# A change to a kernel

A Trainium2 kernel in raw Bass. Each change is traced through the code before it is run; then its result is given, and at the end why.

## The inputs

From the reference program:

~~~python
D_MODEL = 1024
BATCH = 1
SEQ = 512
DEPTH = 2
GRID_W = 64
CTX_LEN = 256
HEAD_DIM = 64
N_GROUPS = 4
MIX_WIDTH = D_MODEL
GROUP_WIDTH = MIX_WIDTH // N_GROUPS
GROUP_HEADS = GROUP_WIDTH // HEAD_DIM
Q_BLOCK = 128
ROPE_THETA = 10000.0
NORM_EPS = 1e-6
NEG_INF = -1e30
GQA_KV_HEADS = 2
MLA_Q_RANK = D_MODEL // 4
MLA_KV_RANK = D_MODEL // 8
MLA_NOPE_DIM = 64
MLA_ROPE_DIM = 32
MLA_V_DIM = GROUP_WIDTH // GROUP_HEADS
RWKV_DECAY_LORA = 64
RWKV_ICLR_LORA = 64
RWKV_GATE_LORA = 160
RWKV_GN_EPS = 64e-5
SWA_KV_HEADS = 2
WINDOW = 128
D_FF = 4 * D_MODEL
A_COLS = GROUP_WIDTH + 2 * GQA_KV_HEADS * HEAD_DIM
B_COLS = MLA_Q_RANK + MLA_KV_RANK + MLA_ROPE_DIM
C_COLS = 3 * GROUP_WIDTH + RWKV_DECAY_LORA + RWKV_ICLR_LORA + RWKV_GATE_LORA
D_COLS = GROUP_WIDTH + 2 * SWA_KV_HEADS * HEAD_DIM
IN_COLS = A_COLS + B_COLS + C_COLS + D_COLS
IN_CUTS = (A_COLS, A_COLS + B_COLS, A_COLS + B_COLS + C_COLS)
kernel_name = 'hybrid_parallel_group_flow_block'
~~~

The reference program's inputs, by name, type and shape:

~~~text
x: float32 [1, 512, 1024]
c: float32 [1, 1024]
ctx: float32 [1, 256, 1024]
c_ctx: float32 [1024]
w_mod: float32 [2, 1024, 6144]
b_mod: float32 [2, 6144]
g_pre_mix: float32 [2, 1024]
g_post_mix: float32 [2, 1024]
g_pre_mlp: float32 [2, 1024]
g_post_mlp: float32 [2, 1024]
w_in: float32 [2, 1024, 2496]
gqa_q_norm: float32 [2, 64]
gqa_k_norm: float32 [2, 64]
mla_q_norm: float32 [2, 256]
mla_kv_norm: float32 [2, 128]
mla_w_uq: float32 [2, 256, 384]
mla_w_ukv: float32 [2, 128, 512]
rwkv_mu: float32 [2, 1056]
rwkv_w0: float32 [2, 2, 256]
rwkv_w2: float32 [2, 2, 64, 256]
rwkv_a0: float32 [2, 2, 256]
rwkv_a2: float32 [2, 2, 64, 256]
rwkv_k_k: float32 [2, 2, 256]
rwkv_k_a: float32 [2, 2, 256]
rwkv_r_k: float32 [2, 4, 64]
rwkv_g2: float32 [2, 160, 256]
rwkv_ln_w: float32 [2, 256]
rwkv_ln_b: float32 [2, 256]
swa_sink: float32 [2, 4]
w_out: float32 [2, 1024, 1024]
w_mlp1: float32 [2, 1024, 4096]
w_mlp2: float32 [2, 4096, 1024]
~~~

## The kernel

This version passes the check below. Parts that the changes do not touch are left out, as marked.

~~~python
from contextlib import ExitStack
import concourse.bass as bass
from concourse import mybir
import numpy as np
ALU = mybir.AluOpType
ACT = mybir.ActivationFunctionType
AX = mybir.AxisListType
F32 = mybir.dt.float32
BF16 = mybir.dt.bfloat16
F32R = mybir.dt.float32r
ds = bass.ds
P = 128
DM = 1024
KT = DM // P
LAT = 512
CTX = 256
TOK = LAT + CTX
NBL, NBC = LAT // P, CTX // P
NB = NBL + NBC
DEPTH = 2
NZ = 20
NMOD = 48
SLOTS = 4
SLAB = 1024
# ... lines 25 to 44 left out
NEG = -1e30
A_Q, A_K, A_V, D_Q, D_K, D_V, C_Q, C_KV = 0, 2, 3, 4, 6, 7, 8, 10
R_R, R_K, R_V, R_WA, R_GL, R_MISC = 11, 13, 15, 17, 18, 19
LAST = DEPTH - 1
# ... lines 49 to 65 left out
W_QB, W_KB, W_VB, W_VA, W_VD = 0, 3072, 6144, 7680, 8448
W_ROPE, W_WMASK, W_UQ, W_UKV = 9472, 11520, 13056, 13824
W_P, W_PT, W_QT = 14336, 15872, 17408
# ... lines 69 to 72 left out
RM, NS_ = TN, ABR
WORK = 18432
F_SLAB = NZ * TOK
F_WORK = F_SLAB + SLOTS * SLAB
FLAT = F_WORK + WORK
W_HI, W_LO, W_SPLIT = 0, KT * TOK, 14336
def backbone(nc, xT_d, cT_d, pcol_d, constf_d, constm_d, rope_d, wmask_d, wmod_d, win_d, wout_d, w1_d, w2_d,
             uq_d, ukv_d, w2a2_d, g2_d, ln_d, smask_d, out_d):
    with ExitStack() as ctx:
# ... lines 82 to 88 left out
        hT = sb("hT", KT * TOK)
        flat = sb("flat", FLAT)
        zT, slab, work = flat[:, 0:F_SLAB], flat[:, F_SLAB:F_WORK], flat[:, F_WORK:FLAT]
# ... lines 92 to 100 left out
        omm = sb("omm", 32)
        small = sb("small", 96)
# ... lines 103 to 105 left out
        ps = ctx.enter_context(nc.psum_tensor("ps", [P, 4096], F32))
        xv = xT[:, :].rearrange("p (k t) -> p k t", k=KT)
        hv = hT[:, :].rearrange("p (k t) -> p k t", k=KT)
        zv = zT[:, :].rearrange("p (k t) -> p k t", k=NZ)
# ... lines 110 to 112 left out
        ident, ones, bd = (kf[:, k * P:(k + 1) * P] for k in (K_ID, K_ONES, K_BD))
# ... lines 114 to 121 left out
        scan_rows, tail_rows = work[:, W_SCAN:W_SCAN + 1536], work[:, 0:1024]
        def wv(at, *dims):
            n = int(np.prod(dims))
            if len(dims) == 1:
                return work[:, at:at + n]
            if len(dims) == 2:
                return work[:, at:at + n].rearrange("p (a b) -> p a b", a=dims[0])
            return work[:, at:at + n].rearrange("p (a b c) -> p a b c", a=dims[0], b=dims[1])
        qB, kB = wv(W_QB, 4, TOK), wv(W_KB, 4, TOK)
        vB, vA = wv(W_VB, NB, 256), wv(W_VA, NB, P)
        vD = wv(W_VD, 8, P)
# ... lines 133 to 139 stand in the diff
        qb = wv(W_QT, 4, P)
        kwin = zT[:, C_KV * TOK:C_KV * TOK + 384]
        mix = hT[:, 4 * TOK:6 * TOK].rearrange("p (b f) -> p b f", b=NB)
        O_AT, SPREAD_AT = 3072, 3584
        ROWS_OF = (0, 2, 1, 3, 0, 1, 2, 3, 0, 2, 1, 3)
        TILE_OF = (0, 1, 2, 3, 6, 7)
        def parts(name, over, at, cols):
            return nc.alloc_sbuf_tensor_at(name, [P, cols], F32R, offset=place[over] + 4 * at)
        wparts = parts("wparts", "work", W_SPLIT, 4 * SLAB)
# ... lines 149 to 181 left out
        HALF = [F_WORK + W_SCAN + x * SCAN_HALF for x in range(2)]
# ... lines 183 to 234 left out
        s_qa = sem("s_qa")
        s_qb = sem("s_qb")
        s_qd = sem("s_qd")
        s_kw = sem("s_kw")
        s_vw = sem("s_vw")
        s_sum = sem("s_sum")
        s_spr = sem("s_spr")
        s_spre = sem("s_spre")
        s_S = sem("s_S")
        s_nm = sem("s_nm")
        s_P = sem("s_P")
        s_es = sem("s_es")
        s_T = sem("s_T")
        s_pta = sem("s_pta")
        s_ptd = sem("s_ptd")
        s_O = sem("s_O")
        s_on = sem("s_on")
# ... lines 252 to 267 left out
        def pair(name):
# ... lines 269 to 276 left out
        s_av, s_ave = pair("s_av"), pair("s_ave")
        s_X, s_Xm, s_Tp = pair("s_X"), pair("s_Xm"), pair("s_Tp")
        s_Z, s_Za, s_Zd = pair("s_Z"), pair("s_Za"), pair("s_Zd")
        s_RM, s_R, s_N, s_Ne = pair("s_RM"), pair("s_R"), pair("s_N"), pair("s_Ne")
        s_c, s_st = sem("s_c"), sem("s_st")
        s_y, s_ye = pair("s_y"), pair("s_ye")
        s_whi = sem("s_whi")
        s_seen = sem("s_seen")
        s_sawslab = sem("s_sawslab")
        s_rout = sem("s_rout")
        s_ot = sem("s_ot")
# ... lines 288 to 299 stand in the diff
            return n == 0 or n % 2 == 1
        def streams(l):
            return ((NBL, 0), (NBC, NBL)) if l < DEPTH - 1 else ((NBL, 0),)
        SQ = 4 * KT
        STEPS = 3
        B_CTX, B_IN, B_OUT = slice(4, 6), slice(1, 3), slice(0, 4, 3)
# ... lines 306 to 308 left out
        def answered(l, s):
            return visit(l, s) - (1 if l == LAST and s > 0 else 0)
# ... lines 311 to 316 left out
        class Chain:
            def __init__(self, eng, s):
                self.eng, self.s, self.n, self.i, self.per, self.mark = eng, s, 0, None, 0, 0
            def link(self, ins):
                ins.then_inc(self.s, 1)
                self.n += 1
                if self.i is None:
                    self.eng.wait_ge(self.s, self.n)
                else:
                    self.eng.wait_ge(self.s, self.i * self.per + self.n)
            def enter(self, i, per):
                self.i, self.per, self.mark = i, per, self.n
            def leave(self, trips):
                assert self.n - self.mark == self.per, (self.n - self.mark, self.per)
                self.n = self.mark + trips * self.per
                self.i = None
# ... lines 333 to 339 left out
        def _(sp):
# ... lines 341 to 353 left out
            for l in range(DEPTH):
# ... lines 355 to 361 left out
                for dst, src in ((rope, rope_d), (wmask, wmask_d), (uq, uq_d[l]), (ukv, ukv_d[l])):
                    sp.dma_start(dst, src).then_inc(s_atab, 16)
# ... lines 364 to 394 left out
        def _(pool):
# ... lines 396 to 398 left out
            def split(q, fill, tile, hi_done=None):
                src = slab[:, q * SLAB:(q + 1) * SLAB]
# ... lines 401 to 407 left out
                pool.tensor_tensor(wlo[q % 2], src, whi[q % 2], ALU.subtract).then_inc(s_used[q], 1)
            def splits(n, per, fill, tile, hi=None):
                with pool.Fori(0, n) as i:
                    ch.enter(i, per * SLOTS if hi is None else 2)
                    for j in range(per):
                        for q in range(SLOTS):
                            k = j * SLOTS + q
                            done = None if hi is None or k < 2 else i * (2 * KT - 2) + (hi + k - 1)
# ... lines 416 to 425 left out
            for l in range(DEPTH):
# ... lines 427 to 429 left out
                pool.memset(vD[:, 0, :], 0.0)
                pool.memset(vD[:, 5, :], 0.0).then_inc(s_pads, 1)
                pool.wait_ge(s_pair, 12 * l + 2)
                pool.memset(zv[:, D_V, 0:P], 0.0)
                pool.memset(zv[:, D_V, P + LAT:TOK], 0.0).then_inc(s_pads, 1)
                pool.wait_ge(s_pair, 12 * (l + 1))
                pool.wait_ge(s_roped, 11 * (l + 1))
                pool.wait_ge(s_pads, 2 * (l + 1))
# ... lines 438 to 444 stand in the diff
                    for k in range(9)[i * 3:i * 3 + 3]:
                        z = zv[:, R_R + k, :]
                        ch.link(pool.tensor_tensor(nbs[:, 1:TOK - 1], z[:, 0:TOK - 2], z[:, 2:TOK], ALU.add))
                        pool.tensor_copy(nbs[:, 0:1], z[:, 1:2])
                        pool.tensor_copy(nbs[:, TOK - 1:TOK], z[:, TOK - 2:TOK - 1])
                        pool.tensor_copy(nbs[:, LAT - 1:LAT], z[:, LAT - 2:LAT - 1])
                        ch.link(pool.tensor_copy(nbs[:, LAT:LAT + 1], z[:, LAT + 1:LAT + 2]))
                        pool.tensor_tensor(z, z, omm[:, k:k + 1].to_broadcast([P, TOK]), ALU.mult)
                        ch.link(pool.tensor_tensor(nbs, nbs, omm[:, 9 + k:10 + k].to_broadcast([P, TOK]), ALU.mult))
                        ch.link(pool.tensor_tensor(z, z, nbs, ALU.add))
                pool.sem_inc(s_shift, 1)
                pool.wait_ge(s_on, mixed(l))
                for i, (dst, src) in enumerate(((w2a2, w2a2_d[l]), (g2a, g2_d[l, :, 0:256]), (g2b, g2_d[l, 0:32, 256:512]),
                                                (smask, smask_d))):
                    pool.dma_start(dst, src).then_inc(s_rtab, 16)
# ... lines 460 to 509 left out
        def _(act):
            nc_ = nc.scalar
            def par(l, name, k=0):
                return pcol[:, l * NPC + PC[name] + k:l * NPC + PC[name] + k + 1]
# ... lines 514 to 516 left out
            def squares(l, which, src, first=0, last=KT):
                t = TOK if which == 0 or l < DEPTH - 1 else LAT
                for k in range(first, last):
# ... lines 520 to 527 left out
                    nc_.activation(sq[:, k, 0:t], src[:, k, 0:t], ACT.Square).then_inc(s_sq, 1)
            def root(n, nb):
                act.wait_ge(s_ssq, n + 1)
                nc_.activation(rcol[:, 0:nb], ps[:, NS:NS + nb] if narrow(n) else rcol[:, 0:nb], ACT.Sqrt,
                               scale=1.0 / DM,
                               bias=eps[:, 0:1]).then_inc(s_rt, 1)
            def first_parts(l, which):
                for k in range(KT):
                    act.wait_ge(s_xn, 16 * l + 4 * which + k + 1)
                    for s, a, b in segs(l, which == 2):
                        ins = nc_.activation(pre_hi[which][:, k, a:b], hv[:, k, a:b], ACT.Identity,
                                             bias=mods[:, l, 12 * which + k, s:s + 1])
                    ins.then_inc(s_h, 1)
            for l in range(DEPTH):
                def mod_rows(done, n, bank_at, row, col):
                    act.wait_ge(done, n)
                    nc_.activation(row[:, col * 512:(col + 1) * 512], ps[:, bank_at * 512:(bank_at + 1) * 512],
                                   ACT.Copy).then_inc(s_modrow, 1)
# ... lines 546 to 564 left out
                for n, tile in enumerate(ORDER):
# ... lines 566 to 569 left out
                    nc_.activation(zv[:, tile, 0:t], ps[:, (q % 2) * 1024:(q % 2) * 1024 + t], ACT.Copy).then_inc(s_ev, 1)
                    if tile in NORMED:
                        act.wait_ge(s_ev, 1 + 60 * l + n + 1)
                        nc_.activation(zv[:, 13 + NORMED.index(tile), :], zv[:, tile, :], ACT.Square).then_inc(s_psq, 1)
                    if n == LOOPED:
                        for width, a, b in ((64, 0, 36), (256, 36, 42), (128, 42, 48)):
                            ins = nc_.activation(small[:, a:b], ps[:, AS + a:AS + b], ACT.Sqrt, scale=1.0 / width,
                                                 bias=eps[:, 0:1])
                        ins.then_inc(s_prt, 1)
                for n in range(12):
                    if n == 2:
                        act.wait_ge(s_roped, 11 * l + 6)
                        nc_.activation(kB[64:96], zv[64:96, R_MISC, :].unsqueeze(1).to_broadcast([32, 4, TOK]),
                                       ACT.Copy).then_inc(s_krc, 1)
# ... lines 584 to 597 left out
                    else:
                        ins = nc_.activation(wv(W_VB + 1024, 512), ps[:, o:o + 512], ACT.Copy)
                    ins.then_inc(s_paire, 1)
                mod_rows(s_used[SLOTS - 1], F_REST[l] + 3, 7, modrow, 1)
                act.wait_ge(s_roped, 11 * (l + 1))
                def queries(group, off):
                    if group == 1:
                        nc_.activation(qb[0:96], qB[0:96, :, ds(off, P)], ACT.Copy, scale=96.0 ** -0.5).then_inc(s_qb, 1)
                    else:
                        q, tile, done = ((qa, A_Q, s_qa), None, (qd, D_Q, s_qd))[group]
# ... lines 608 to 653 stand in the diff
                nc_.activation(zv[:, R_GL, :], zv[:, R_GL, :], ACT.Sigmoid)
                nc_.activation(zv[0:32, R_MISC, :], zv[0:32, R_MISC, :], ACT.Sigmoid).then_inc(s_gate, 1)
                for n in range(4):
                    nc_.activation(rn[:, n, :], zv[:, R_K + n % 2, :], ACT.Square, scale=par(l, "k_k", n)).then_inc(s_kkq, 1)
                mod_rows(s_used[SLOTS - 1], F_REST[l] + 4, 4, scan_rows, 0)
                for n in range(12):
                    if n == 7:
                        mod_rows(s_used[SLOTS - 1], F_REST[l] + 5, 4, scan_rows, 1)
                    if n == 2:
                        act.wait_ge(s_kks, l + 1)
                        nc_.activation(small[:, 0:48], ps[:, KS:KS + 48], ACT.Sqrt).then_inc(s_kkr, 1)
# ... lines 665 to 669 left out
                    elif n < 6:
# ... lines 671 to 673 left out
                        nc_.activation(kd[:, n - 2, :], aa[:, n - 2, :], ACT.Identity, scale=par(l, "k_a", n - 2),
                                       bias=omm[:, 16 + n:17 + n]).then_inc(s_aa, 1)
# ... lines 676 to 684 left out
                for n in range(4):
                    act.wait_ge(s_cs, 4 * l + n + 1)
                    src = sg[:, n, :] if n >= 2 else cs[:, n, :]
# ... lines 688 to 690 left out
                    nc_.activation(ei[:, n, :], src, ACT.Exp, scale=DECAY).then_inc(s_ex, 1)
                    act.wait_ge(s_dec, 4 * l + n + 1)
                    nc_.activation(cs[:, n, :], src, ACT.Exp, scale=-DECAY).then_inc(s_ex, 1)
                mod_rows(s_used[SLOTS - 1], F_REST[l] + 7, 4, scan_rows, 0)
                def masked_keys(s, x):
                    act.wait_ge(s_ak[x], visit(l, s) + 1)
                    nc_.activation(cells(-1, HALF[x] + AKR, [1, 1024]), ps[:, 2048 * x + 1024:2048 * x + 2048],
                                   ACT.Copy).then_inc(s_ake[x], 1)
# ... lines 699 to 713 left out
                def out_part(f, t):
                    if f in (4, 5):
                        act.wait_ge(s_ot, 2 * l + 2)
                        src = ps[:, 2048 + (f % 2) * 1024:2048 + (f % 2) * 1024 + t]
                    else:
                        src = hv[:, f, 0:t]
                    nc_.activation(o_hi[:, f, 0:t], src, ACT.Copy).then_inc(s_ote, 1)
                nbk = NB if l < DEPTH - 1 else NBL
                t = nbk * P
                for s in range(STEPS):
# ... lines 724 to 727 left out
                    for x in range(2):
                        act.wait_ge(s_kt[x], n + 1)
                        nc_.activation(cells(-1, HALF[x] + TOKS, [1, 1024]), ps[:, 2048 * x + 1024:2048 * x + 2048],
                                       ACT.Copy).then_inc(s_ke[x], 1)
                    for x in range(2):
                        act.wait_ge(s_an[x], n + 1)
                        nc_.activation(cells(-1, HALF[x] + AN, [1, 512]), ps[:, 2048 * x + 512:2048 * x + 1024],
                                       ACT.Copy).then_inc(s_ane[x], 1)
# ... lines 736 to 740 left out
                    for x in range(2):
                        act.wait_ge(s_av[x], n + 1)
                        nc_.activation(cells(-1, HALF[x] + AV, [1, 512]), ps[:, 2048 * x + 1536:2048 * x + 2048],
                                       ACT.Copy).then_inc(s_ave[x], 1)
# ... lines 745 to 747 left out
                    if s == 0:
                        act.wait_ge(s_bonps, l + 1)
                        nc_.activation(bon[:, :], ps[:, BONUS:BONUS + NB * 4], ACT.Copy).then_inc(s_bon, 1)
                    for x in range(2):
                        act.wait_ge(s_Z[x], n + 1)
                        nc_.activation(cells(-1, HALF[x] + ZZ, [1, 512]), ps[:, 2048 * x:2048 * x + 512],
                                       ACT.Copy).then_inc(s_Za[x], 1)
                    for x in range(2):
                        act.wait_ge(s_N[x], n + 1)
                        nc_.activation(cells(-1, HALF[x] + NS_, [1, 512]), bank(-1, 2048 * x, [512, 2], [1, 256]),
                                       ACT.Copy).then_inc(s_Ne[x], 1)
# ... lines 759 to 772 left out
                with act.Fori(0, KT // SLOTS) as i:
                    for q in range(SLOTS):
                        act.wait_ge(s_tile[q], 1 + i + (TILES * l + T_OUT + 1))
                        src = ps[:, (q % 2) * 1024:(q % 2) * 1024 + t]
                        nc_.activation(zT[:, ds(i * (SLOTS * TOK) + (KT + q) * TOK, t)], src, ACT.Square).then_inc(s_sq, 1)
                        nc_.activation(zT[:, ds(i * (SLOTS * TOK) + q * TOK, t)], src, ACT.Copy).then_inc(s_ev, 1)
# ... lines 779 to 799 left out
        def _(dve):
# ... lines 801 to 810 left out
            V.tensor_reduce(pick[:, :], ident.rearrange("p (q m) -> p m q", q=4)[:, 0:2, :], AX.X, ALU.add).then_inc(s_silu, 1)
# ... lines 812 to 820 left out
            def token_sums(n, t):
# ... lines 822 to 825 left out
                V.tensor_reduce(rcol[:, 0:t // P], own, AX.X, ALU.add).then_inc(s_ssq, 1)
            def inverse(n, t):
# ... lines 828 to 830 left out
                V.reciprocal(rcol[:, 0:t // P], rcol[:, 0:t // P]).then_inc(s_rec, 1)
# ... lines 832 to 873 left out
            for l in range(DEPTH):
# ... lines 875 to 878 left out
                ch.link(V.tensor_scalar(omm[:, 22:26], pars(l, "sink", 4), -1.0, None, ALU.mult))
# ... lines 880 to 899 left out
                for n, (tile, name) in enumerate(((A_Q, "q_norm"), (A_Q + 1, "q_norm"), (A_K, "k_norm"),
                                                  (C_Q, "cq_norm"), (C_KV, "ckv_norm"))):
                    if n == 0:
                        dve.wait_ge(s_prt, l + 1)
                        V.reciprocal(small[:, 0:48], small[:, 0:48]).then_inc(s_prec, 1)
# ... lines 905 to 910 left out
                for n, (where, tile) in enumerate(ROPES):
# ... lines 912 to 915 left out
                    x = qB[0:p, tile, 0:LAT] if where == "q" else zv[0:p, tile, 0:LAT]
                    dst = zv[:, D_V, P:P + LAT] if tile == D_K and where == 64 else x
                    o, at = turned_at(n), (W_VB if n < 7 else W_PT) + (n % 2) * LAT
                    tmp = work[0:p, at:at + LAT]
                    dve.wait_ge(s_rot, 11 * l + n + 1)
                    V.tensor_tensor(tmp, ps[0:p, o:o + LAT], rope[0:p, tab + 1, :], ALU.mult)
                    ch.link(V.tensor_tensor(x, x, rope[0:p, tab, :], ALU.mult))
                    if tile == D_K and where == 64:
                        dve.wait_ge(s_pair, 12 * l + 2)
# ... lines 925 to 985 stand in the diff
                V.reciprocal(small[:, 0:48], small[:, 0:48]).then_inc(s_krec, 1)
                for n in range(4):
                    dve.wait_ge(s_ksp, 4 * l + n + 1)
                    o = 2048 + (n % 2) * 1024
                    V.scalar_tensor_tensor(out=nkk[:, n, :], in0=zv[:, R_K + n % 2, :], scalar=omm[:, 26 + n:27 + n], in1=ps[:, o:o + TOK],
                                           op0=ALU.mult, op1=ALU.mult).then_inc(s_kkn, 1)
# ... lines 992 to 1062 left out
                def variances(sl):
                    ch.link(V.tensor_reduce(by_head(spans, sl), heads(squared, PAIR_), AX.X, ALU.add))
                    V.tensor_scalar(by_head(spans, sl), by_head(spans, sl), 1.0 / 64, GN_EPS, ALU.mult,
                                    ALU.add).then_inc(s_rout, 1)
# ... lines 1067 to 1072 left out
                def out_rest(f):
                    dve.wait_ge(s_ote, KT * l + OUT_ORDER.index(f) + 1)
                    src = ps[:, 2048 + (f % 2) * 1024:2048 + (f % 2) * 1024 + nbk * P] if f in (4, 5) else hv[:, f, 0:nbk * P]
                    V.tensor_tensor(o_lo[:, f, 0:nbk * P], src, o_hi[:, f, 0:nbk * P], ALU.subtract).then_inc(s_otl, 1)
                for s in range(STEPS):
# ... lines 1078 to 1090 left out
                    for j, half in enumerate(LEVELS):
# ... lines 1092 to 1098 left out
                        for x in range(2):
                            dve.wait_ge(s_Tp[x], 5 * n + j + 1)
                            t = cells(-1, HALF[x] + TN, [256 + half, 2], [2 * half, 128 // half], [1, half])
                            V.tensor_tensor(t, t, bank(-1, 2048 * x + 1024, [128, 2], [half, 128 // half], [1, half]),
                                            ALU.add).then_inc(s_tn[x], 1)
# ... lines 1104 to 1128 left out
                    for k in range(4 if s < STEPS - 1 else 3):
# ... lines 1130 to 1133 left out
                        add = cells(-1, HALF[x] + NS_, [384, 2], [1, 128]) if i == 0 else \
# ... lines 1135 to 1198 left out
        def _(pe):
            def mm(out, lhsT, rhs, start=True, stop=True):
                return pe.matmul(out, lhsT, rhs, start=start, stop=stop)
# ... lines 1202 to 1269 left out
            for l in range(DEPTH):
# ... lines 1271 to 1410 left out
                        rotate(n + 1)
                pe.wait_ge(s_paire, 12 * (l + 1))
                ring_row(7)
                keep_clock(0, 2)
                pe.wait_ge(s_modrow, MOD_FROM[l] + 2)
                mod_columns(modrow, 2, COL_PREP)
# ... lines 1417 to 1511 stand in the diff
                    if n == 6:
                        pe.wait_ge(s_kkn, 4 * l + 3)
                        ring_row(4)
                    if n >= 2:
                        pe.wait_ge(s_rpe, 12 * l + n - 1)
                    o = (n % 2) * 1024
                    if n < 2:
                        for b in range(NB):
                            ins = pe.transpose(ps[:, o + b * P:o + (b + 1) * P], zv[:, R_V + n, b * P:(b + 1) * P], ident)
                    elif n < 10:
# ... lines 1522 to 1809 left out
def constants():
# ... lines 1811 to 1837 left out
        before = (lambda a, b: a < b) if g == 0 else (lambda a, b: a > b)
# ... lines 1839 to 1847 left out
    wmask = np.full((NBL, P, 384), NEG, np.float32)
    key = np.arange(384)[None, :] - P
    for b in range(NBL):
        at = b * P + key
# ... lines 1852 to 1856 left out
def kernel(**inputs):
# ... lines 1858 to 1882 left out
    kf, km, rope, wmask, smask = constants()
# ... lines 1884 to 1911 left out
~~~

## The check

Each version is built for the chip and then run in the instruction-level simulator with its race detector on. The run must end, and the outputs must be finite and agree with the reference within bounds. A version can fail by a data race, a semaphore race, a deadlock, NaN or inf, wrong values, a read of memory that it has not written, or a refusal by the build. The simulator fills memory that was never written with NaN and refuses most reads of bytes that still belong to an earlier tile. The race detector takes semaphore waits and drains, with what follows from them, as order. Queue order serves between TensorE's matmuls and transposes, except in the row-tile case below; on another engine it does not order a compute instruction's write after an earlier compute instruction's read, whatever the distance. It also counts as data races, when nothing orders them, two engines on one PSUM bank and 32-partition quadrant, reads included; two matmuls from different row tiles of one tiling mode into one bank and quadrant; and two Pool instructions in which different Q7 cores both read or both write the same 16 partitions, the cores being counted from each operand's start partition. A wait on an engine's compute instruction covers its earlier compute instructions. Most reads of SBUF or PSUM bytes last written under another tensor's name are refused, padding included.

## Change 1, to the kernel above

~~~diff
--- before.py
+++ after.py
@@ -133,7 +133,8 @@
         rope = wv(W_ROPE, 4, LAT)
         wmask = wv(W_WMASK, NBL, 384)
         uq, ukv = wv(W_UQ, 2, 384), wv(W_UKV, 512)
-        prob, probT = wv(W_P, 2, TOK), wv(W_PT, 2, TOK)
+        prob = wv(W_P, 2, TOK)
+        turned_probs = (wv(W_PT, 2, TOK), hT[:, 4 * TOK:6 * TOK].rearrange("p (r t) -> p r t", r=2))
         qa, qd = (zT[:, t * TOK:t * TOK + 2 * P].rearrange("p (r t) -> p r t", r=2) for t in (C_Q, C_Q + 1))
         over_sum = zT[:, C_Q * TOK + 2 * P:C_Q * TOK + 3 * P]
         vwin = zT[:, C_KV * TOK + 384:C_KV * TOK + 768]
@@ -288,12 +289,16 @@
         s_ote = sem("s_ote")
         s_otl = sem("s_otl")
         s_out = sem("s_out")
-        def scored(l, b0):
-            return (NB * 12 + 4) * l + (12 * NBL + 2 if b0 else 0)
-        def scored_all(l):
-            return scored(l, 0) + (NB * 12 + 4 if l < LAST else NBL * 12 + 2)
-        def turned_before(l, b0):
-            return 12 * (NB * l + b0)
+        def nblocks(l):
+            return NB if l < LAST else NBL
+        def heads_before(l, b):
+            return 12 * (NB * l + b)
+        def pairs_before(l, b):
+            return 6 * (NB * l + b)
+        def pairs_of(l):
+            return [(b, p) for b in range(nblocks(l)) for p in range(6)]
+        def keys_of(b, h):
+            return CTX if b >= NBL else 640 if h >= 8 else TOK
         def mixed(l):
             return 1 + 6 * (NB * (l + 1) if l < LAST else NB * l + NBL)
         def narrow(n):
@@ -438,7 +443,7 @@
                 pool.wait_ge(s_modT, l + 1)
                 nbs = zv[:, A_V, :]
                 for i in range(NBL):
-                    pool.wait_ge(s_S, 1 + scored(l, 0) + 12 * i)
+                    pool.wait_ge(s_S, 1 + heads_before(l, i))
                     pool.tensor_copy(kwin, zv[:, D_V, i * P:i * P + 384]).then_inc(s_kw, 1)
                     pool.wait_ge(s_O, 1 + 6 * (NB * l + i))
                     pool.tensor_copy(vwin, work[:, W_VD + i * P:W_VD + i * P + 384]).then_inc(s_vw, 1)
@@ -608,46 +613,49 @@
                         nc_.activation(q, zv[:, tile:tile + 2, ds(off, P)], ACT.Copy, scale=0.125).then_inc(done, 1)
                 for group in range(3):
                     queries(group, 0)
-                for n, b0 in streams(l):
-                    nk = NB if b0 == 0 else NBC
-                    heads0, turned0 = scored(l, b0), turned_before(l, b0)
-                    def exps(h, at):
-                        w = 640 if h >= 8 and b0 == 0 else nk * P
-                        act.wait_ge(s_nm, at + (h + 1))
-                        nc_.activation(prob[:, h % 2, 0:w], ps[:, (h % 2) * 1024:(h % 2) * 1024 + w], ACT.Exp,
-                                       bias=small[:, h:h + 1], accum_out=small[:, 16 + h:17 + h]).then_inc(s_P, 1)
-                        if h >= 8:
-                            nc_.activation(small[:, 32 + h:33 + h], par(l, "sink", ROWS_OF[h]), ACT.Exp,
-                                           bias=small[:, h:h + 1]).then_inc(s_es, 1)
-                    act.wait_ge(s_T, 1 + turned0)
-                    exps(0, heads0)
-                    exps(1, heads0)
-                    with act.Fori(0, n) as i:
-                        at = i * 12 + heads0
-                        done = i * 12 + turned0
-                        def turned(h):
-                            act.wait_ge(s_T, 1 + done + (h + 1))
-                            act.wait_ge(s_O, 1 + i * 6 + (turned0 // 2 + h // 2))
-                            w = LAT if nk == NB else P
-                            nc_.activation(probT[:, h % 2, 0:w], ps[:, 2048:2048 + w], ACT.Copy).then_inc(s_pta, 1)
-                        for p in range(6):
-                            def exps_of(h):
-                                exps(h % 12, at + (12 if h >= 12 else 0))
-                            turned(2 * p)
-                            if p in (1, 2):
-                                exps_of(2 * p + 2)
-                            turned(2 * p + 1)
-                            act.wait_ge(s_spr, i * 6 + (turned0 // 2 + p + 1))
-                            act.wait_ge(s_on, 1 + i * 6 + (turned0 // 2 + p))
-                            nc_.activation(over_sum, ps[:, SPREAD_AT:SPREAD_AT + P], ACT.Copy).then_inc(s_spre, 1)
-                            if p not in (1, 2):
-                                exps_of(2 * p + 2)
-                            exps_of(2 * p + 3)
-                            if p % 2:
-                                act.wait_ge(s_S, 1 + at + 4 * (p // 2 + 1))
-                                queries(p // 2, i * P + P if b0 == 0 else (b0 + 1) * P - i * P)
-                act.wait_ge(s_P, 1 + scored_all(l))
-                act.wait_ge(s_qd, l * (NB + 1) + 1 + (NB if l < LAST else NBL))
+                def exps(b, h):
+                    w = keys_of(b, h)
+                    act.wait_ge(s_nm, heads_before(l, b) + h + 1)
+                    nc_.activation(prob[:, h % 2, 0:w], ps[:, (h % 2) * 1024:(h % 2) * 1024 + w], ACT.Exp,
+                                   bias=small[:, h:h + 1], accum_out=small[:, 16 + h:17 + h]).then_inc(s_P, 1)
+                    if h >= 8:
+                        nc_.activation(small[:, 32 + h:33 + h], par(l, "sink", ROWS_OF[h]), ACT.Exp,
+                                       bias=small[:, h:h + 1]).then_inc(s_es, 1)
+                def turned(b, h):
+                    pair = pairs_before(l, b) + h // 2
+                    act.wait_ge(s_T, 1 + heads_before(l, b) + h + 1)
+                    if pair >= 2:
+                        act.wait_ge(s_O, 1 + pair - 1)
+                    w = LAT if b < NBL else P
+                    nc_.activation(turned_probs[pair % 2][:, h % 2, 0:w], ps[:, 2048:2048 + w], ACT.Copy).then_inc(s_pta, 1)
+                def over_sums(b, p):
+                    pair = pairs_before(l, b) + p
+                    act.wait_ge(s_spr, pair + 1)
+                    act.wait_ge(s_on, 1 + pair)
+                    nc_.activation(over_sum, ps[:, SPREAD_AT:SPREAD_AT + P], ACT.Copy).then_inc(s_spre, 1)
+                act.wait_ge(s_T, 1 + heads_before(l, 0))
+                exps(0, 0)
+                exps(0, 1)
+                order = pairs_of(l)
+                for at, (b, p) in enumerate(order):
+                    then = order[at + 1] if at + 1 < len(order) else None
+                    turned(b, 2 * p)
+                    if p not in (1, 2):
+                        turned(b, 2 * p + 1)
+                    if then:
+                        exps(then[0], 2 * then[1])
+                    if p in (1, 2):
+                        turned(b, 2 * p + 1)
+                    if then:
+                        exps(then[0], 2 * then[1] + 1)
+                    if at:
+                        over_sums(*order[at - 1])
+                    if p % 2 and b < nblocks(l) - 1:
+                        act.wait_ge(s_S, 1 + heads_before(l, b) + 4 * (p // 2 + 1))
+                        queries(p // 2, (b + 1) * P)
+                over_sums(*order[-1])
+                act.wait_ge(s_P, 1 + heads_before(l, nblocks(l)))
+                act.wait_ge(s_qd, NB * l + nblocks(l))
                 act.wait_ge(s_on, mixed(l))
                 act.wait_ge(s_shift, l + 1)
                 nc_.activation(zv[0:64, R_WA, :], zv[0:64, R_WA, :], ACT.Tanh)
@@ -925,61 +933,54 @@
                     V.tensor_tensor(dst, x, tmp, ALU.add).then_inc(s_roped, 1)
                 dve.wait_ge(s_paire, 12 * (l + 1))
                 columns(2, 0, 2, COL_PREP)
-                for n, b0 in streams(l):
-                    nk = NB if b0 == 0 else NBC
-                    win = b0 == 0
-                    heads0, turned0 = scored(l, b0), turned_before(l, b0)
-                    def peak(h, at, i):
-                        dve.wait_ge(s_S, 1 + at + (h + 1))
-                        o = (h % 2) * 1024
-                        src = ps[:, o:o + (640 if h >= 8 and win else nk * P)]
-                        if h >= 8 and win:
-                            ch.link(V.tensor_tensor(ps[:, o:o + 384], ps[:, o:o + 384],
-                                                    work[:, ds(i * 384 + W_WMASK, 384)], ALU.add))
-                        nm = small[:, h:h + 1]
-                        ins = V.tensor_reduce(nm, src, AX.X, ALU.max, negate=True)
-                        if h >= 8:
-                            ch.link(ins)
-                            sink = 22 + ROWS_OF[h]
-                            V.tensor_tensor(nm, nm, omm[:, sink:sink + 1], ALU.min).then_inc(s_nm, 1)
-                        else:
-                            ins.then_inc(s_nm, 1)
-                    peak(0, heads0, None)
-                    peak(1, heads0, None)
-                    with dve.Fori(0, n) as i:
-                        at = i * 12 + heads0
-                        done = i * 12 + turned0
-                        pairs = i * 6 + turned0 // 2
-                        ch.enter(i, (8 if win else 4) + 2)
-                        def turned(h):
-                            dve.wait_ge(s_T, 1 + done + (h + 1))
-                            dve.wait_ge(s_O, 1 + pairs + h // 2)
-                            a = LAT if win else P
-                            n_ = P if h >= 8 or not win else CTX
-                            V.tensor_copy(probT[:, h % 2, a:a + n_], ps[:, 2560:2560 + n_]).then_inc(s_ptd, 1)
-                        def inverse_sums(p):
-                            sm = small[:, 16 + 2 * p:18 + 2 * p]
-                            dve.wait_ge(s_P, 1 + at + (2 * p + 2))
-                            if p >= 4:
-                                dve.wait_ge(s_es, i * 4 + (turned0 // 3 + 2 * p - 6))
-                                ch.link(V.tensor_tensor(sm, sm, small[:, 32 + 2 * p:34 + 2 * p], ALU.add))
-                            V.reciprocal(sm, sm).then_inc(s_sum, 1)
-                        def normed(p):
-                            dve.wait_ge(s_O, 1 + pairs + (p + 1))
-                            dve.wait_ge(s_spre, pairs + (p + 1))
-                            V.tensor_tensor(hT[:, ds(i * P + (TILE_OF[p] * TOK + b0 * P), P)], ps[:, O_AT:O_AT + P], over_sum,
-                                            ALU.mult).then_inc(s_on, 1)
-                        for p in range(6):
-                            turned(2 * p)
-                            inverse_sums(p)
-                            for h in (2 * p + 2, 2 * p + 3):
-                                if h % 2 and p not in (1, 2):
-                                    turned(2 * p + 1)
-                                peak(h % 12, at + (12 if h >= 12 else 0), i)
-                            if p in (1, 2):
-                                turned(2 * p + 1)
-                            normed(p)
-                        ch.leave(n)
+                def peak(b, h):
+                    dve.wait_ge(s_S, 1 + heads_before(l, b) + h + 1)
+                    o = (h % 2) * 1024
+                    src = ps[:, o:o + keys_of(b, h)]
+                    if h >= 8 and b < NBL:
+                        ch.link(V.tensor_tensor(ps[:, o:o + 384], ps[:, o:o + 384], wmask[:, b, :], ALU.add))
+                    nm = small[:, h:h + 1]
+                    ins = V.tensor_reduce(nm, src, AX.X, ALU.max, negate=True)
+                    if h >= 8:
+                        ch.link(ins)
+                        sink = 22 + ROWS_OF[h]
+                        V.tensor_tensor(nm, nm, omm[:, sink:sink + 1], ALU.min).then_inc(s_nm, 1)
+                    else:
+                        ins.then_inc(s_nm, 1)
+                def turned(b, h):
+                    pair = pairs_before(l, b) + h // 2
+                    dve.wait_ge(s_T, 1 + heads_before(l, b) + h + 1)
+                    if pair >= 2:
+                        dve.wait_ge(s_O, 1 + pair - 1)
+                    a, n_ = (P, P) if b >= NBL else (LAT, P if h >= 8 else CTX)
+                    V.tensor_copy(turned_probs[pair % 2][:, h % 2, a:a + n_], ps[:, 2560:2560 + n_]).then_inc(s_ptd, 1)
+                def inverse_sums(b, p):
+                    sm = small[:, 16 + 2 * p:18 + 2 * p]
+                    dve.wait_ge(s_P, 1 + heads_before(l, b) + 2 * p + 2)
+                    if p >= 4:
+                        dve.wait_ge(s_es, 4 * (NB * l + b) + 2 * p - 6)
+                        ch.link(V.tensor_tensor(sm, sm, small[:, 32 + 2 * p:34 + 2 * p], ALU.add))
+                    V.reciprocal(sm, sm).then_inc(s_sum, 1)
+                def normed(b, p):
+                    pair = pairs_before(l, b) + p
+                    dve.wait_ge(s_O, 1 + pair + 1)
+                    dve.wait_ge(s_spre, pair + 1)
+                    at = TILE_OF[p] * TOK + b * P
+                    V.tensor_tensor(hT[:, at:at + P], ps[:, O_AT:O_AT + P], over_sum, ALU.mult).then_inc(s_on, 1)
+                peak(0, 0)
+                peak(0, 1)
+                order = pairs_of(l)
+                for at, (b, p) in enumerate(order):
+                    then = order[at + 1] if at + 1 < len(order) else None
+                    turned(b, 2 * p)
+                    inverse_sums(b, p)
+                    if then:
+                        for h in range(2):
+                            peak(then[0], 2 * then[1] + h)
+                    turned(b, 2 * p + 1)
+                    if at:
+                        normed(*order[at - 1])
+                normed(*order[-1])
                 dve.wait_ge(s_shift, l + 1)
                 dve.wait_ge(s_kkr, l + 1)
                 ch.link(V.tensor_scalar(small[:, 0:48], small[:, 0:48], 1e-12, None, ALU.max))
@@ -1417,95 +1418,95 @@
                 pe.wait_ge(s_roped, 11 * (l + 1))
                 pe.wait_ge(s_krc, l + 1)
                 pe.wait_ge(s_pads, 2 * (l + 1))
-                for n, b0 in streams(l):
-                    win = b0 == 0
-                    nk = NB if win else NBC
-                    heads0, turned0 = scored(l, b0), turned_before(l, b0)
-                    asked = l * (NB + 1) + b0 + 1
-                    def scores(p, freed, nth):
-                        grp = p // 2
-                        if grp != 1:
-                            pe.wait_ge(s_P, 1 + freed)
-                        pe.wait_ge((s_qa, s_qb, s_qd)[grp], nth)
-                        if grp == 1:
-                            for h in (2 * p, 2 * p + 1):
-                                pe.wait_ge(s_P, freed + h % 2)
-                                o, hh = (h % 2) * 1024, ROWS_OF[h]
-                                if win:
-                                    mm(ps[:, o:o + LAT], qb[0:96, hh, :], kB[0:96, hh, 0:LAT])
-                                    o += LAT
-                                mm(ps[:, o:o + CTX], qb[0:96, hh, :], kB[0:96, hh, LAT:TOK]).then_inc(s_S, 1)
-                            return
-                        q, k = ((qa, A_K), None, (qd, D_K))[grp]
-                        if win:
-                            for g in range(2):
-                                rows = slice(64 * g, 64 * g + 64)
-                                if grp == 0:
-                                    mm(ps[:, g * 1024:g * 1024 + LAT], q[rows, p % 2, :], zv[rows, k, 0:LAT])
-                                else:
-                                    mm(ps[:, g * 1024:g * 1024 + 384], q[rows, p % 2, :], kwin[rows, :])
-                        if win and grp == 2:
-                            for g in range(2):
-                                rows = slice(64 * g, 64 * g + 64)
-                                mm(ps[:, g * 1024 + 384:g * 1024 + LAT], q[rows, p % 2, :], zv[rows, k, LAT:LAT + P])
+                def scores(b, p):
+                    win, grp, freed = b < NBL, p // 2, heads_before(l, b) + 2 * p
+                    if win and p == 4:
+                        pe.wait_ge(s_kw, NBL * l + b + 1)
+                    pe.wait_ge((s_qa, s_qb, s_qd)[grp], NB * l + b + 1)
+                    if grp == 1:
+                        for h in (2 * p, 2 * p + 1):
+                            pe.wait_ge(s_P, freed + h % 2)
+                            o, hh = (h % 2) * 1024, ROWS_OF[h]
+                            if win:
+                                mm(ps[:, o:o + LAT], qb[0:96, hh, :], kB[0:96, hh, 0:LAT])
+                                o += LAT
+                            mm(ps[:, o:o + CTX], qb[0:96, hh, :], kB[0:96, hh, LAT:TOK]).then_inc(s_S, 1)
+                        return
+                    pe.wait_ge(s_P, 1 + freed)
+                    q, k = ((qa, A_K), None, (qd, D_K))[grp]
+                    if win:
                         for g in range(2):
                             rows = slice(64 * g, 64 * g + 64)
-                            o, a = (g * 1024 + LAT, LAT + P if grp == 2 else LAT) if win else (g * 1024, LAT)
-                            mm(ps[:, o:o + TOK - a], q[rows, p % 2, :], zv[rows, k, a:TOK]).then_inc(s_S, 1)
-                    scores(0, scored(l, b0), asked)
-                    with pe.Fori(0, n) as i:
-                        at = i * 12 + heads0
-                        done = i * 12 + turned0
-                        pairs = i * 6 + turned0 // 2
-                        def turns(h):
-                            pe.wait_ge(s_P, 1 + at + (h + 1))
-                            pe.wait_ge(s_pta, 1 + done + h)
-                            pe.wait_ge(s_ptd, 1 + done + h)
-                            for b in range(5 if win and h >= 8 else nk):
-                                c = 2048 + b * (P if win else 512)
-                                ins = pe.transpose(ps[:, c:c + P], prob[:, h % 2, b * P:(b + 1) * P], ident)
-                            ins.then_inc(s_T, 1)
-                        def spread_sums(p):
-                            pe.wait_ge(s_sum, pairs + (p + 1))
-                            for g in range(2):
-                                c = 16 + 2 * p + g
-                                ins = mm(ps[64 * g:64 * g + 64, SPREAD_AT:SPREAD_AT + P],
-                                         small[:, c:c + 1].to_broadcast([P, 64]), ident)
-                            ins.then_inc(s_spr, 1)
-                        def output(p):
-                            pe.wait_ge(s_pta, 1 + done + (2 * p + 2))
-                            pe.wait_ge(s_ptd, 1 + done + (2 * p + 2))
-                            pe.wait_ge(s_on, 1 + pairs + p)
-                            grp = p // 2
-                            if win and p == 4:
-                                pe.wait_ge(s_vw, i + (NBL * l + 1))
-                            kb = list(range(NB)) if win else list(range(NBL, NB))
-                            if grp == 2 and win:
-                                kb = [None, None, None, NBL, NBL + 1]
-                            for j, b in enumerate(kb):
-                                for g in range(2):
-                                    if grp == 0:
-                                        v = vA[:, b, 64 * g:64 * g + 64]
-                                    elif grp == 1:
-                                        hh = ROWS_OF[2 * p + g]
-                                        v = vB[:, b, 64 * hh:64 * hh + 64]
-                                    elif b is None:
-                                        v = vwin[:, j * P + 64 * g:j * P + 64 * g + 64]
-                                    else:
-                                        v = vD[:, b + 2, 64 * g:64 * g + 64]
-                                    ins = mm(ps[64 * g:64 * g + 64, O_AT:O_AT + P], v, probT[:, g, j * P:(j + 1) * P],
-                                             j == 0, j == len(kb) - 1)
-                            ins.then_inc(s_O, 1)
-                        for p in range(6):
-                            turns(2 * p)
-                            if win and p == 3:
-                                pe.wait_ge(s_kw, i + (NBL * l + 1))
-                            scores((p + 1) % 6, at + (2 * p + 2), i + (asked + (1 if p == 5 else 0)))
-                            turns(2 * p + 1)
-                            spread_sums(p)
-                            output(p)
+                            if grp == 0:
+                                mm(ps[:, g * 1024:g * 1024 + LAT], q[rows, p % 2, :], zv[rows, k, 0:LAT])
+                            else:
+                                mm(ps[:, g * 1024:g * 1024 + 384], q[rows, p % 2, :], kwin[rows, :])
+                    if win and grp == 2:
+                        for g in range(2):
+                            rows = slice(64 * g, 64 * g + 64)
+                            mm(ps[:, g * 1024 + 384:g * 1024 + LAT], q[rows, p % 2, :], zv[rows, k, LAT:LAT + P])
+                    for g in range(2):
+                        rows = slice(64 * g, 64 * g + 64)
+                        o, a = (g * 1024 + LAT, LAT + P if grp == 2 else LAT) if win else (g * 1024, LAT)
+                        mm(ps[:, o:o + TOK - a], q[rows, p % 2, :], zv[rows, k, a:TOK]).then_inc(s_S, 1)
+                def turns(b, h):
+                    done = heads_before(l, b) + h
+                    pe.wait_ge(s_P, 1 + done + 1)
+                    pe.wait_ge(s_pta, 1 + done)
+                    pe.wait_ge(s_ptd, 1 + done)
+                    for k in range(keys_of(b, h) // P):
+                        c = 2048 + k * (P if b < NBL else 512)
+                        ins = pe.transpose(ps[:, c:c + P], prob[:, h % 2, k * P:(k + 1) * P], ident)
+                    ins.then_inc(s_T, 1)
+                def spread_sums(b, p):
+                    pair = pairs_before(l, b) + p
+                    pe.wait_ge(s_sum, pair + 1)
+                    if pair:
+                        pe.wait_ge(s_spre, pair)
+                    for g in range(2):
+                        c = 16 + 2 * p + g
+                        ins = mm(ps[64 * g:64 * g + 64, SPREAD_AT:SPREAD_AT + P],
+                                 small[:, c:c + 1].to_broadcast([P, 64]), ident)
+                    ins.then_inc(s_spr, 1)
+                def output(b, p):
+                    win, pair, done = b < NBL, pairs_before(l, b) + p, heads_before(l, b) + 2 * p + 2
+                    pe.wait_ge(s_pta, 1 + done)
+                    pe.wait_ge(s_ptd, 1 + done)
+                    pe.wait_ge(s_on, 1 + pair)
+                    grp = p // 2
+                    if win and p == 4:
+                        pe.wait_ge(s_vw, NBL * l + b + 1)
+                    kb = list(range(NB)) if win else list(range(NBL, NB))
+                    if grp == 2 and win:
+                        kb = [None, None, None, NBL, NBL + 1]
+                    for j, k in enumerate(kb):
+                        for g in range(2):
+                            if grp == 0:
+                                v = vA[:, k, 64 * g:64 * g + 64]
+                            elif grp == 1:
+                                hh = ROWS_OF[2 * p + g]
+                                v = vB[:, k, 64 * hh:64 * hh + 64]
+                            elif k is None:
+                                v = vwin[:, j * P + 64 * g:j * P + 64 * g + 64]
+                            else:
+                                v = vD[:, k + 2, 64 * g:64 * g + 64]
+                            ins = mm(ps[64 * g:64 * g + 64, O_AT:O_AT + P], v,
+                                     turned_probs[pair % 2][:, g, j * P:(j + 1) * P], j == 0, j == len(kb) - 1)
+                    ins.then_inc(s_O, 1)
+                order = pairs_of(l)
+                scores(0, 0)
+                for at, (b, p) in enumerate(order):
+                    turns(b, 2 * p)
+                    if at + 1 < len(order):
+                        scores(*order[at + 1])
+                    turns(b, 2 * p + 1)
+                    if at:
+                        spread_sums(*order[at - 1])
+                        output(*order[at - 1])
+                spread_sums(*order[-1])
+                output(*order[-1])
                 ring_row(4)
-                pe.wait_ge(s_P, 1 + scored_all(l))
+                pe.wait_ge(s_P, 1 + heads_before(l, nblocks(l)))
                 pe.wait_ge(s_on, mixed(l))
                 pe.wait_ge(s_shift, l + 1)
                 for n in range(12):
~~~

### Trace

1. The hunks in order.
- Views: `probT` becomes `turned_probs`, buffer 0 in `work` at W_PT, buffer 1 in hT tiles 4 and 5.
- Counters: `scored`, `scored_all`, `turned_before` go; `heads_before`, `pairs_before`, `pairs_of`, `keys_of` come.
- Pool: the `s_S` wait before `kwin`.
- ACT: exps, turned copies, `over_sum`, queries, unrolled over 36 pairs (l=0) or 24 (l=1).
- DVE: peaks, turned copies, sums and `normed`, unrolled; `normed` lags by one pair.
- PE: scores, turns, spread and output, unrolled; spread and output lag by one pair.

2. Is buffer 1 free space of the same kind? `TILE_OF` is (0,1,2,3,6,7), so `normed` never writes tiles 4 and 5 (columns 3072..4607). The view `mix` has those columns for later code. Buffer 0 is [2,768] at 15872..17407, ending at W_QT. `hT` and `flat` come from the same `sb` call form with no dtype given. Every byte PE reads was written through the same tensor: 768 columns for p 0..3 (ACT 0..511, DVE 512..767), 640 for a windowed p≥4 (DVE 128 columns, PE j up to 4), 256 for context (ACT 0..127, DVE 128..255). Neither NaN nor another name's bytes arises. The placement of `modrow` and any alias over hT is in left-out lines; nothing printed puts live data in tiles 4 and 5 during attention.

3. Counters. Old streams issued two extra heads each, hence the old +4 per layer. New: l=0 has 72 heads, l=1 has 48. Final `s_P` wait at l=1: 1+heads_before(1,4)=1+12*10=121, and 1+72+48=121 under the offset of one that the old waits carried. `s_nm` has no offset before or after. `s_es` at p=4, 5: 4*(NB*l+b)+2 and +4, matching heads 8..11. `s_on` at l=0 ends at 37, `mixed(0)`=37; at l=1, 61 both ways. The left-out lines are untouched by the diff; in the printed lines the removal covers the old helpers' users.

4. Queries. Three initial calls per layer plus one per group for b < nblocks-1: 6 at l=0, 4 at l=1. PE asks NB*l+b+1: 1..6, then 7..10; ACT's final `s_qd` wait is 6, then 10. Could `qa` be overwritten too early? At p=1 ACT waits `s_S` ≥ 1+heads+4, when both group 0 pairs are scored. At p=3 it is 8 and at p=5 it is 12, covering `qb` and `qd`. The offset (b+1)*128 reaches 512 for block 4 and 640 for block 5, as before.

5. Reuse of the turned buffers. `turned` for pair n waits `s_O` ≥ n, meaning outputs 0..n-2 are complete. Pair 2: ≥2, so output(0) is done; pair 35: ≥35, so output 33 is done. Pairs 0 and 1 have no wait. For buffer 0 the earlier user is the rope scratch: ACT waits `s_roped` 11, and DVE's `s_T` wait follows PE's `s_roped` wait. Where hT tiles 4 and 5 feed the projections, those are completed before the last of those ropes. Layer 1 starts at pair 36, so parity continues. Closed.

6. `prob` reuse. exps of the next even head follow turned(2p), which waited `s_T` for the transpose reading slot 0. The odd one follows turned(2p+1) in both branches, p in (1,2) included. Closed.

7. PSUM. Scores use banks 0..3 after `s_P`: for groups 0 and 2 both earlier exps, for group 1 freed+h%2, the previous head of the same slot. DVE's peak reads precede ACT's exps through `s_nm`. Row-tiled scores g=0 and g=1 go to different banks, so the row-tile collision in the Trainium skill's "PSUM — Partial Sum Buffer" does not arise. Banks 4 and 5: each `turns` waits `s_pta` and `s_ptd` ≥ 1+done. Context transposes at 2048 and 2560 match ACT and DVE. Bank 6: output(n) waits `s_on` ≥ 1+n, so `normed(n-1)` has read. Bank 7: can spread(n) overwrite sums that ACT is still copying, now that it lags? The added `pe.wait_ge(s_spre, pair)` closes it.

8. `over_sum` is single. ACT writes pair n after `s_on` ≥ 1+n, and DVE reads after `s_spre` ≥ n+1. Its columns 256..383 of tile C_Q lie beside `qa`, which ends at 255. Closed.

9. `small` columns. The lag keeps sums alive longer. exps(b+1,0) writes column 16 in iteration (b,5); spread(b,0) ran in (b,1), and ACT waited its `s_spr` in `over_sums(b,0)` there. The last pair, columns 26 and 27, is read by spread in (b+1,0) and rewritten in (b+1,4), after ACT's `s_spr` waits. DVE's reciprocal precedes the rewrite through `s_nm`. Bias columns are re-peaked only after DVE's `s_P` waits. The two-step writes in `peak` and `inverse_sums` keep `ch.link`; outside a loop it waits for its own count, which keeps growing correctly.

10. Deadlock, middle iteration n. PE: turns even needs exps from iteration n-1; scores(n+1) needs the same `s_P` and the queries. turns odd needs both copies of the even head; ACT and DVE each issue that copy first, needing `s_O` ≥ n, set by output(n-2) in PE iteration n-1. spread(n-1) needs `s_sum` ≥ n, issued by DVE in iteration n-1, and `s_spre` ≥ n-1, from `over_sums(n-2)` in ACT iteration n-1. That call needs spread(n-2), PE iteration n-1, and `normed(n-3)`, DVE iteration n-2. output(n-1) needs `normed(n-2)`, DVE iteration n-1, which needs output(n-2). Every dependence points backwards.

11. First and last. Iteration 0 skips the lagged parts; spread(0) in iteration 1 has no `s_spre` wait. In the last iteration ACT and DVE finish pair n-1, PE issues spread and output of the last pair, and each tail `over_sums` and `normed` follows. No queue waits on something behind itself.

12. Pool. kwin(i) waits 12*i heads, all scored by iteration (i-1,4); vwin(i) waits 6*i outputs, the last now in (i,0). PE needs `s_kw` at (i,3) and `s_vw` at output(i,4), in (i,5). kwin(1) also stands behind vwin(0), which waits only for zero outputs. Both reuses remain guarded.

13. After attention, PE's read of hT for pair 35 is covered by `s_O`, then `s_on`; Pool, ACT and PE wait `mixed(l)`, and DVE waited `s_O` itself. `wmask[:, b, :]` is [128,384], matching the PSUM slice, and `tensor_tensor` has one PSUM input. Operands are legal.

14. Forecast: nothing printed fails. The riskiest new access is the write of hT tiles 4 and 5 as the second buffer, closed by `s_O` ≥ 1+pair-1 and by `TILE_OF` skipping those tiles. The residual risk is an unseen user of those tiles.

Verdict before the run: it passes the check (chance of passing: 86 in 100).

### Result

The version passed the check. It also gave the right result on a Trainium2 chip.

## Why change 1 passed

A near version failed with a data race:

~~~text
PsumBankConflict: PSUM bank conflict (core 0): Activation READ(ps) and the earlier PE WRITE(ps) both use PSUM bank 7, partitions 0-31, and nothing orders them: the earlier instruction is PE instruction #2039 and engine Activation is only synchronized with PE instructions through #2034.
Prior Instruction I-8849 :  PE Matmult wait:S[s_sum]>=36 out=[dt.float32@ps_set+3584:[[4096, 64], [1, 128]]] in=[dt.float32@kf_set:[[640, 128], [1, 128]], dt.float32@small_set+26:[[96, 128], [0, 64]]] start_tensor_calc=True stop_tensor_calc=True tile_size=(128, 64) tile_position=(0, 0) 
[cut]
~~~

From that version to this one:

~~~diff
--- before.py
+++ after.py
@@ -1460,5 +1460,8 @@
                     ins.then_inc(s_T, 1)
                 def spread_sums(b, p):
-                    pe.wait_ge(s_sum, pairs_before(l, b) + p + 1)
+                    pair = pairs_before(l, b) + p
+                    pe.wait_ge(s_sum, pair + 1)
+                    if pair:
+                        pe.wait_ge(s_spre, pair)
                     for g in range(2):
                         c = 16 + 2 * p + g
~~~

The weak place is bank 7, where the single `SPREAD_AT` area is written by `spread_sums` and copied by ACT's `over_sums`. It holds through `if pair: pe.wait_ge(s_spre, pair)`, which the near version lacks.

Its message shows the PE write with `s_sum` >= 36 and `small` column 26, so l=0, b=5, p=5, pair 35. The ACT read is likely `over_sums` of pair 34, ordered only after PE #2034. The spacing fits: #2034 as the last matmul of spread 34, four matmuls of context output 34 (2 key blocks x 2 halves), then #2039.

Inside a layer, `turns` of the following pair waits `s_pta` for a copy that ACT issues after the older `over_sums`. The layer's last spread has no following `turns`. Its `s_sum` wait, and output 34's wait `s_on` >= 35, say nothing of ACT's read for pair 34. `s_spre` >= 35 does.

In the earlier kernel `turned(2p)` on ACT followed the previous pair's `over_sum` copy, and PE's `turns(2 * p + 1)` waited for it before `spread_sums(p)`.

The PSUM page of the Trainium skill states that two engines on one bank and quadrant collide, reads included, and the message applies that rule. This version also ran correctly on the chip; the near version's chip run: not run.

The trace in hindsight. Step 7 decided it: it asked whether the lagging spread could overwrite sums ACT still copies, and quoted the `s_spre` wait. It did not narrow this to the layer's last pair, where the wait is indispensable. The recounted values agree: 121 for `s_P`, 37 and 61 for `s_on`, queries up to 6 then 10, `s_O` >= 35 for pair 35. Steps 2 and 5 leaned partly on left-out lines, namely allocation and earlier users of hT tiles 4 and 5; the pass settles that doubt for the check, and the chip run gave right results too.

To carry over. When a pipeline change lets a producer lag by one step but keeps a single PSUM buffer, check that each overwrite waits for the other engine's read of the previous contents, especially at the tail, where the next iteration's waits that ordered it indirectly are absent.
